# A change to a kernel

A Trainium2 kernel in raw Bass. Each change is traced through the code before it is run; then its result is given, and at the end why.

## The inputs

From the reference program:

~~~python
D_MODEL = 1024
BATCH = 1
SEQ = 1024
DEPTH = 1
D_MIX = D_MODEL
ATT_HEADS = 8
ATT_KV_HEADS = 2
ATT_HEAD_DIM = D_MIX // 16
ATT_WIDTH = ATT_HEADS * ATT_HEAD_DIM
ATT_KV_WIDTH = ATT_KV_HEADS * ATT_HEAD_DIM
WINDOW = 128
MLSTM_HEADS = 4
MLSTM_WIDTH = D_MIX - ATT_WIDTH
MLSTM_HEAD_DIM = MLSTM_WIDTH // MLSTM_HEADS
MLSTM_CHUNK = 64
QK_CONV_WIDTH = 4
IN_COLS = ATT_WIDTH + 2 * ATT_KV_WIDTH + 4 * MLSTM_WIDTH + 2 * MLSTM_HEADS
X_HEADS = 4
X_HEAD_DIM = D_MODEL // X_HEADS
MEM_LEN = 256
D_FF = 2816
FFN_CONV_WIDTH = 3
RMS_EPS = 1e-6
NEG_BIG = -1e30
CHUNK = 64
HEAD_DIM = 64
D_RWKV = 512
D_ATT = 512
D_MIX_2 = D_RWKV + D_ATT
N_RWKV_HEADS = D_RWKV // HEAD_DIM
N_ATT_HEADS = D_ATT // HEAD_DIM
LORA_W = 64
LORA_A = 64
N_LEFT_CHUNKS = 8
BAND = (N_LEFT_CHUNKS + 1) * CHUNK
REL_CLIP = 128
N_REL = CHUNK + REL_CLIP
GN_EPS = 64e-5
D_SHIFT = 4 * D_RWKV + LORA_W + LORA_A
D_IN = D_SHIFT + 4 * D_ATT
_drawn_inputs = setup_inputs
def setup_inputs(seed=0):
    out = dict(first_inputs(seed))
    for name, value in second_inputs(seed + 1).items():
        if name != "x":
            out[name + "_2"] = value
    return out
def setup_inputs(seed=0):
    import zlib
    import numpy as np
    out = dict(_drawn_inputs(seed))
    spreads = {}
    factors = {'norm_mix_g': 6.933,
     'conv_qk_b': 41.621,
     'attn_sinks': 38.528,
     'norm_xattn_g': 8.0,
     'norm_mem_g': 8.0,
     'norm_ffn_g': 3.826,
     'conv_ffn_b': 5.488,
     'norm_final_g': 2.873,
     'b_ada_2': 4.604,
     'w2_2': 5.276,
     'k_k_2': 200.0,
     'k_a_2': 17.404,
     'lnx_g_2': 12.647,
     'lnx_b_2': 64.0,
     'q_norm_g_2': 22.724,
     'k_norm_g_2': 22.964,
     'rel_bias_2': 30.922}
    for name, (base, spread) in spreads.items():
        noise = np.random.default_rng([zlib.crc32(name.encode()), seed]).standard_normal(out[name].shape)
        drawn = base * np.exp(spread * noise) if base else spread * noise
        out[name] = jnp.asarray(drawn.astype(out[name].dtype))
    for name, factor in factors.items():
        out[name] = (out[name] * factor).astype(out[name].dtype)
    return out
~~~

## The kernel

This version passes the check below. Parts that the changes do not touch are left out, as marked.

~~~python
from contextlib import ExitStack
import concourse.bass as bass
from concourse import mybir
F32 = mybir.dt.float32
F32R = mybir.dt.float32r
TOTAL = 52736
ALU = mybir.AluOpType
ACT = mybir.ActivationFunctionType
AX = mybir.AxisListType
MUL, ADD, SUB, MAX, MIN = ALU.mult, ALU.add, ALU.subtract, ALU.max, ALU.min
EH = 0.6065306597126334
SC = 0.25 * 128.0 ** -0.5
# ... lines 13 to 33 left out
class Signals:
# ... lines 35 to 49 left out
    def mark(self, engine, name):
# ... lines 51 to 238 left out
class Job:
    def __init__(self, name, w, c0, cn, count, src, ready, step, drain, N=512, K=8, cut=8, rows=128, dst=None,
                 view=None, func=ACT.Copy, scale=1.0, wait=(), half=0, base=0):
        self.name, self.w, self.c0, self.cn, self.count, self.src, self.ready = name, w, c0, cn, count, src, ready
        self.step, self.drain, self.N, self.K, self.cut, self.rows, self.dst = step, drain, N, K, cut, rows, dst
        self.view, self.func, self.scale, self.half, self.base = view or (lambda ps: ps), func, scale, half, base
# ... lines 245 to 248 left out
class Norm:
    def __init__(self, src, ready, gain, parts, free=(), T=512, bias=None, to=None, extra=()):
        self.src, self.ready, self.gain, self.hi, self.lo, self.sq = src, ready, gain, parts[0], parts[1], parts[2]
        self.to, self.squares = to or parts[3], parts[4]
        self.split, self.free, self.T, self.bias, self.extra = to is None, list(free), T, bias, list(extra)
# ... lines 254 to 257 left out
def normed(tag):
    return lambda k: [("rms.v", "lo", tag, k)]
def tables(m):
# ... lines 261 to 265 left out
    for h in range(2):
        src, ok = (m.HA0, m.HX)[h], normed(f"mix{h}")
        w = d["w_in"]
        first = (src, ok, "copy", "gemm.a") if h else (m.RAW, lambda k: [("raw.v", "lo", k)], "scaled", "gemm.v")
        job(f"aq{h}", w, 0, 128, 4, *first, scale=0.125, dst=lambda t, h=h: m.aqT[:, t, hs(h)])
# ... lines 271 to 274 left out
        job(f"mqk{h}", w, 768, 128, 8, src, ok, "conv_m", "gemm.a", cut=2, half=h, wait=[] if h else UP("pe", "raw"),
# ... lines 276 to 278 left out
        job(f"mo{h}", w, 2304, 128, 4, *first, cut=2, func=ACT.Tanh, scale=0.5,
            dst=lambda t, h=h: m.mo[:, t, hs(h)])
        job(f"out{h}", d["w_out"], 0, 128, 8, m.MX[h], lambda k, h=h: [("mix.v", "lo", h, k)], "add", "gemm.v",
            cut=4 if h else 8, dst=lambda t, h=h: m.xs[h][t], wait=lambda t: [("x", 7)], half=h)
        job(f"q{h}", d["wq"], 0, 128, 8, m.H2[h], normed(f"x{h}"), "copy", "gemm.a",
            dst=lambda t, h=h: m.qx[:, t, hs(h)], wait=UP("pe", "kv0"))
        job(f"o{h}", d["wo"], 0, 128, 8, m.H2[h], lambda k, h=h: [("cross.v", "lo", n) for n in range(4 * h, 4 * h + 4)],
            "add", "gemm.v", dst=lambda t, h=h: m.xs[h][t], half=h,
            wait=lambda t, h=h: [("gemm.v", "ev", f"out{h}", t)])
        job(f"ug{h}", d["w_up"], 0, 128, 22, m.HB, normed(f"ffn{h}"), "conv_f", "gemm.a", half=h,
            dst=lambda t: m.gf[t], wait=UP("pe", "down0" if h else "o1"))
        job(f"uu{h}", d["w_up"], 2816, 128, 22, m.HB, normed(f"ffn{h}"), "up", "gemm.v", half=h)
        job(f"down{h}", d["w_down"], 0, 128, 8, (m.ghi, m.glo), lambda k, h=h: [("ffn.v", "lo", h, k)], "add",
            "gemm.v", K=22, dst=lambda t, h=h: m.xs[h][t], half=h,
            wait=lambda t, h=h: [("gemm.v", "ev", f"o{h}", t)])
        w, src, ok = d["w_in2"], m.H2[h], normed(f"n2{h}")
# ... lines 295 to 309 left out
    job("kx", d["wkv"], 0, 128, 8, m.HM, normed("mem"), "copy", "gemm.a", N=256, dst=lambda t: m.kx[:, t, :],
        wait=UP("pe", "kv0"))
    for c in range(2):
        job(f"vx{c}", d["wkv"], 1024 + 512 * c, 512, 2, m.HM, normed("mem"), "copy", "gemm.a",
# ... lines 314 to 317 left out
    norms = {
        "mix0": Norm(m.xh[0], lambda k: [(f"xp{k // 2}", 0)], col("g_mix"), m.HA0),
        "mix1": Norm(m.xh[1], lambda k: [("xh1", 0)], col("g_mix"), m.HX, UP("v", "mix0")),
        "mem": Norm(m.memT, lambda k: [("mem", 0)], col("g_mem"), m.HM, mldone, T=256),
# ... lines 322 to 327 left out
    for h in range(2):
        free = UP("pe", ("up1", "down1")[h])
        norms[f"fin{h}"] = Norm(m.xs[h], added(f"down{h}"), col("g_fin"), m.H2[h], free, to=m.xs[h])
        norms[f"n2{h}"] = Norm(m.xs[h], lambda k, h=h: [("rms.v", "o", f"fin{h}", k)],
                               lambda k: m.gs2[:, k:k + 1], m.H2[h], [*free, ("upto", "v", f"fin{h}")],
                               bias=lambda k: m.mod[:, k:k + 1], extra=[("ada.v", "gs2")])
# ... lines 334 to 346 left out
def chain(*streams):
    rest = []
    for g in streams:
        ended = False
        while not ended:
            steps, ended = advance(g)
            if isinstance(steps, float):
                yield steps
                continue
            rest += steps
            if not ended:
                yield rest
                rest = []
    return rest
def staggered(units, depth):
    units, live = list(units), []
    while units or live:
        if units and len(live) < depth:
            live.append(units.pop(0))
# ... lines 366 to 387 left out
def work(step):
    name, *x = step
    if name == "mm":
        return [("pe", 3 * (x[5] - x[4]) * (0.227 if x[0].N == 512 else 0.12))]
# ... lines 392 to 404 left out
    if name == "rms_out":
# ... lines 406 to 421 left out
    return {
# ... lines 423 to 427 left out
        "rms_rcp": [("v", 3.4)], "hs_sq": [("a", 0.65)],
# ... lines 429 to 440 left out
class Order:
    def __init__(self, m):
# ... lines 443 to 447 left out
        self.busy, self.now, self.done = dict.fromkeys(("pe", "v", "a", "g"), 0.0), 0.0, set()
# ... lines 449 to 468 left out
    def flow(self, main, *sides):
        sides = [[self.busy["pe"], i, g, False] for i, g in enumerate(sides)]
        live = sides + ([[0.0, len(sides), main, True]] if main else [])
        while live:
            pe = self.busy["pe"]
            s = min(live, key=lambda s: (max(s[0], pe), s[1]))
            self.now = max(s[0], pe)
            Places.given = []
            try:
                steps = next(s[2])
            except StopIteration as e:
                live.remove(s)
                steps = e.value or []
            if isinstance(steps, float):
                s[0] = steps
                if s[3] or len(live) == 1:
                    self.busy["pe"] = max(pe, min(steps, *[x[0] for x in live if x is not s] or [steps]))
                continue
            end = late = ready = 0.0 if s[3] else self.now
            for step in steps:
                if step[0] == "slab" and not self.slabs[step[1]][5]:
                    self.steps.append(step)
                    continue
                chained = step[0][:3] == "ev_" or step[0] == "hs_sum"
                self.steps.append(step)
                late = max(late, self.placed(step, end if chained else ready))
                if step[0] not in ("pre_x", "pre_add", "pre_i"):
                    end = late
            for x in Places.given:
                x[2] = max([self.busy.get(e[0].split(".")[-1], late) for e in x[1]], default=late)
            if not s[3]:
                s[0] = end + 0.2
    def room(self, *needs):
# ... lines 502 to 506 left out
    def after(self, *names):
        while not self.done.issuperset(names):
            yield self.now + 0.5
    def mark(self, name):
        self.steps.append(("mark", name))
# ... lines 512 to 526 left out
    def drained(self, j, t, b, q):
        self.banks.give(b, (j.drain, "ev", j.name, t))
        if j.aside:
            i, free = self.stage.take()
            j.staged[t] = (self.m.staging[i], free, i)
            if j.name[:2] not in ("bq", "bk"):
                event = {"shift": ("shift.a", "silu") if j.name[0] == "g" else ("shift.v", "o")}.get(j.step, (j.drain, "ev"))
                self.store(i, j, t, *event, j.name, t)
        if j.step in ("conv_m", "conv_f", "shift"):
            self.conv += 1
            if j.step == "conv_m":
                self.pending += [("conv_t", j, t), ("conv_o", j, t)]
            return ("ev_" + j.step, j, t, b, q, self.conv - 1)
        return ("ev_" + j.step, j, t, b, q)
    def gemmT(self, name, first=0, count=None):
        j = self.jobs[name]
        for t in range(first, first + (j.count if count is None else count)):
            while j.aside and not self.stage.free:
                yield self.stored(True) or self.now + 0.5
            b, free = self.banks.take()
            self.tile += 1
            steps = self.stored()
            for k0 in range(0, j.K, 8):
                kn = min(8, j.K - k0)
                q = self.slab(j.w, k0, kn, j.c0 + t * 128, j.cn)
                steps.append(("slab", q))
                at = k0
                for k in range(k0, k0 + kn):
                    if (k + 1) % j.cut == 0 and k < j.K - 1 and k < k0 + kn - 1:
                        yield [*steps, ("mm", j, b, free, q, at, k + 1), *self.pending[0:1]]
                        steps, at, self.pending = [], k + 1, self.pending[1:]
                steps.append(("mm", j, b, free, q, at, k0 + kn))
            yield [*steps, self.drained(j, t, b, q)]
        self.done.add(name)
    def gemmN(self, name):
        j = self.jobs[name]
        kn = min(8, 1024 // j.cn)
        got = [self.banks.take() for _ in range(j.count)]
# ... lines 565 to 572 left out
        for t in range(j.count):
# ... lines 574 to 576 left out
            steps.append(self.drained(j, t, got[t][0], q))
        self.done.add(name)
        yield steps
    def rms(self, tag, room=lambda *needs: ()):
        n = self.norms[tag]
        yield [("rms_sq", tag)]
        yield [("rms_add", tag, 0)]
        yield [("rms_add", tag, 1), ("rms_add", tag, 2)]
        yield from room((self.banks, 1))
        b, free = self.banks.take()
        self.banks.give(b, ("rms.v", "mean", tag))
        yield [("rms_sum", tag, b, free)]
        yield from room((self.pairs, 1))
        b, free = self.pairs.take()
        steps = [("rms_rcp", tag, b, free)]
        for k in range(8):
            steps.append(("rms_out", tag, k, b))
            if k % 2 and k < 7:
                yield steps
                steps = []
        self.pairs.give(b, ("rms.v", "o", tag, 7))
        self.done.add(tag)
        return steps
    def ada(self):
        for i in range(12):
            while self.tile < 5 + 3 * i:
                yield self.now + 0.5
            yield from self.room((self.banks, 2))
            b, free = self.banks.take()
            q = self.slab(self.m.d["w_ada"], 0, 8, 256 * i, 256, False)
            self.banks.give(b, ("ada.v", "row", i))
            yield [("slab", q), ("ada_mm", i, b, free, q)]
            yield from self.room((self.banks, 1))
            b, free = self.banks.take()
            self.banks.give(b, ("ada.v", "mod", i))
            yield [("ada_t", i, b, free)]
        self.done.add("ada")
        yield [("ada_end",)]
    def window(self, n, jp):
        u = 2 * n + jp
        yield from self.after("ha", *[("ws", u - 1)] * (u > 0), *["a1"] * (n > 3))
        yield from self.room((self.pairs, 1), (self.P, 1))
        self.done.add(("ws", u))
        b, free = self.pairs.take()
        p, pfree = self.P.take()
        st = self.stat()
        self.pairs.give(b, ("win.v", "max", n, jp))
        yield [("win_s", n, jp, b, free, p, pfree, st)]
        yield [("win_x", n, jp, p, st)]
        yield [("win_p", n, jp, p, st)]
        if u:
            yield from self.after(("wt", u - 1))
        yield from self.room((self.pairs, 1), (self.PT, 1))
        self.done.add(("wt", u))
        b, free = self.pairs.take()
        self.P.give(p, ("win.pe", "t", n, jp))
        q, qfree = self.PT.take()
        self.pairs.give(b, ("win.a", "pt", n, jp), *([("win.v", "pt", n, jp)] if n else []))
        yield [("win_t", n, jp, b, free, p, q, qfree)]
        yield from self.room((self.banks, 1))
        b, free = self.banks.take()
        self.PT.give(q, ("win.pe", "o", n, jp))
        self.banks.give(b, ("win.a", "o", n, jp))
        yield [("win_o", n, jp, b, free, q)]
        self.done.add(("win", u))
    def windows(self, units):
        while units:
            yield from self.window(*units.pop(0))
    def attended(self):
        yield from self.after(*[("win", u) for u in range(16)])
        self.done.add("att")
        yield [("mark", "att")]
    def gate_logs(self):
        for h in range(2):
            yield from self.after(f"gate{h}", "ha")
            yield [("gates_log", h)]
    def gates(self):
        yield from self.after("g")
        yield from self.room((self.pairs, 1))
        b, free = self.pairs.take()
        self.pairs.give(b, ("gates.v", "m"))
        yield [("gates_f", b, free)]
        yield [("gates_scan", b)]
        yield [("gates_max",)]
        yield [("gates_exp",)]
        yield from self.room((self.banks, 1))
        b, free = self.banks.take()
        self.banks.give(b, ("gates.v", "mc"))
        yield [("gates_t", b, free)]
        self.done.add("gates")
    def mlstm(self, *heads):
        for h in heads:
            yield from self.after("att", "gates")
            for first, second, e, f in (("ml_e", "ml_q", ("ml.v", "e", h), ("ml.v", "dec", h)),
                                        ("ml_s", "ml_k", ("ml.v", "sc", h), ("ml.a", "kt", h))):
                for name, event in ((first, e), (second, f)):
                    yield from self.room((self.pairs, 1))
                    b, free = self.pairs.take()
                    self.pairs.give(b, event)
                    yield [(name, h, b, free)]
                    if name == "ml_e":
                        yield [("ml_x", h)]
            for c in range(8):
                yield from self.room((self.banks, 1 + (c < 7)))
                b, free = self.banks.take()
                b2, free2 = self.banks.take() if c < 7 else (None, None)
                if c < 7:
                    self.banks.give(b2, ("ml.v", "C", h, c))
                yield [("ml_c", h, c, b, free, b2, free2)]
                self.banks.give(b, ("ml.v", "h", h, c))
                yield [("ml_h", h, c, b)]
            yield from self.room((self.pairs, 1))
            b, free = self.pairs.take()
            self.pairs.give(b, ("ml.v", "mix", h))
            yield [("ml_o", h, b, free)]
    def begun(self):
        j, held = self.jobs["aq0"], []
        p, free = self.pairs.take()
        for t in range(4):
            b, bfree = self.banks.take()
            q = self.slab(j.w, 0, 8, j.c0 + 128 * t, 128)
            self.tile += 1
# ... lines 699 to 707 stand in the diff
            self.P.give(i, ha)
        for i in range(2):
            self.PT.give(i, ha)
        self.done.add("ha")
        yield [("mark", "ha"), ("alibi",)]
        yield from self.after("mix1")
    def flagged(self, name, *steps):
        self.done.add(name)
        yield list(steps)
    def cross(self, n):
        b, free = self.pairs.take()
        p, pfree = self.P.take()
        st = self.stat()
        self.pairs.give(b, ("cross.a", "x", n))
        yield [("cross_s", n, b, free, p, pfree, st)]
        b, free = self.pairs.take()
        self.P.give(p, ("cross.pe", "t", n))
        q, qfree = self.PT.take()
        self.pairs.give(b, ("cross.a", "pt", n), ("cross.v", "pt", n))
        yield [("cross_t", n, b, free, p, q, qfree)]
        b, free = self.pairs.take()
        self.PT.give(q, ("cross.pe", "o", n))
        self.pairs.give(b, ("cross.v", "lo", n))
        return [("cross_o", n, b, free, q)]
    def ffn(self, half):
        for t in range(23):
            if t < 22:
                yield from self.gemmT(f"ug{half}", t, 1)
            if t:
                yield from self.gemmT(f"uu{half}", t - 1, 1)
    def last_norms(self, h):
        rest = yield from self.rms(f"fin{h}")
        again = self.rms(f"n2{h}")
        yield [*rest, ("mark", f"fin{h}"), *next(again)]
        return (yield from again)
    def head_norm(self, tag, places):
        s = self.heads[tag]
        n = len(s.src)
        yield from self.room((places, 1))
        b, bfree = places.take()
        for j in range(n):
            yield [("hs_sq", tag, j), ("hs_sum", tag, j, b, bfree)]
        places.give(b, ("hs.v", "mean", tag) if not s.l2 else ("hs.a", "root", tag))
        yield [("hs_fin", tag, b)]
        yield from self.room((places, 1))
        b, free = places.take()
        places.give(b, ("hs.v", "rr", tag))
        yield [("hs_t", tag, b, free)]
        for j in range(n):
            yield from self.room((places, 1))
            b, free = places.take()
            places.give(b, ("hs.v", "o", tag, j))
            yield [("hs_o", tag, j, b, free)]
        self.done.add(tag)
        return []
    def norm_qk(self, h, j):
        tag, m = f"qk{h}{j}", self.m
        yield from self.after(f"bk{h}{j}")
        got = [self.jobs[f"{name}{h}{j}"] for name in ("bq", "bk")]
        tl = [g.staged[0][0] for g in got]
        before = f"qk{h}{j - 1}" if j else "qk03" if h else "kk0"
        self.heads[tag] = Scaling(tl, lambda i: [("gemm.a", "ev", got[i].name, 0)],
                                  [("hs.pe", "o", before, 1 if h or j else 3)],
                                  lambda i: m.col(("qng", "kng")[i]), tl, 480, late=[("shift.v", "qng")])
        yield (yield from self.head_norm(tag, self.eight))
        for i in range(2):
            self.store(got[i].staged[0][2], got[i], 0, "hs.v", "o", tag, i)
    def norms_qk(self, h):
        for j in range(4):
            yield from self.norm_qk(h, j)
        self.done.add(f"qk{h}")
    def projs(self, h):
        for j in range(4):
            for name in ("bq", "bk", "bg"):
                yield from self.gemmT(f"{name}{h}{j}")
        yield from self.gemmN(f"av{h}2")
    def say(self, *steps):
        yield list(steps)
    def band(self, j, n):
        if n == 2 and 0 < j < 3:
            yield [("band_load", j + 1)]
        u = 8 * j + n
        if u:
            yield from self.after(("s", u - 1))
        yield from self.room((self.pairs, 1 + (n > 3)), (self.P, 2))
        self.done.add(("s", u))
        got = [self.pairs.take() for _ in range(1 + (n > 3))]
        banks = [(2 * got[a * (n > 3)][0] + a * (n < 4), got[a * (n > 3)][1]) for a in range(2)]
        p = [self.P.take() for _ in range(2)]
# ... lines 797 to 804 left out
        for a in range(2):
            if u + a:
                yield from self.after(("t", 2 * u + a - 1))
            yield from self.room((self.pairs, 1), (self.PT, 1))
# ... lines 809 to 813 left out
            self.done.add(("t", 2 * u + a))
# ... lines 815 to 818 left out
        self.done.add(("band", j, n))
        self.pairs.give(b, ("band.v", "y", j, n))
        yield [("band_y", j, n, b)]
    def lane(self, units):
        yield from self.after("open")
        while units:
            yield from self.band(*units.pop(0))
    def lora(self, half, places):
        yield [("lora_t", half)]
        for j in range(4):
            yield from self.room((places, 2))
# ... lines 830 to 834 left out
            self.done.add(("lora", half, j))
    def prepare(self, half, places):
        yield from self.room((places, 1))
        b, free = places.take()
        for j in range(4):
            yield from self.after(("lora", half, j))
# ... lines 841 to 844 left out
    def pre(self, cp):
# ... lines 846 to 856 left out
        def one(step, *release):
            yield from self.room((P8, 2))
            yield [use2(step, *release)]
        yield [("g_load", cp)]
        for i in range(3):
            yield from self.room((P8, 1))
# ... lines 863 to 866 left out
        self.done.add(("read", cp))
# ... lines 868 to 870 left out
        for l in range(5):
            yield from one(("pre_up", cp, l), "pre.v", "X", cp, l)
            if l < 4:
                yield from one(("pre_turn", cp, l), "pre.v", "T", cp, l)
            yield from one(("pre_add", cp, l), "pre.v", "TT", cp, l)
        self.done.add(("pre", cp))
    def seq(self, cp):
        P8 = self.eight
        yield from self.room((P8, 1))
        yb, yfree = P8.take()
        for par in range(2):
            yield from self.room((P8, 2))
# ... lines 883 to 886 left out
            yield from self.room((P8, 1))
# ... lines 888 to 893 left out
        self.done.add(("state", cp))
    def puts_out(self, cp):
        P8 = self.eight
        yield from self.after(("state", cp))
# ... lines 898 to 900 left out
        yield [("seq_var", cp)]
        yield [("seq_norm", cp)]
        yield [("seq_gain", cp)]
        yield from self.room((P8, 1))
        b, free = P8.take()
        P8.give(b, ("seq.v", "yr", cp))
        yield [("seq_out", cp, b, free)]
        self.done.add(("seq", cp))
    def pres(self):
        yield from self.after("prep0", "gemm0")
        for cp in range(8):
            if cp > 1:
                yield from self.after(("seq", cp - 2))
            if cp == 4:
                yield from self.after("prep1", "g1")
            yield from self.pre(cp)
    def seqs(self):
        yield from self.after(("pre", 0))
        yield [("seq_0",)]
        for cp in range(8):
            yield from self.after(("pre", cp))
            yield from self.seq(cp)
    def outs(self):
        for cp in range(8):
            yield from self.puts_out(cp)
    def rotated(self, half):
        if not half:
            yield (yield from self.last_norms(1))
            yield [("spill", 1), ("mark", "spill"), ("consts",)]
            for i in range(8):
                self.stage.give(i, ("spill", 1), ("upto", "a", "spill"), ("upto", "v", "spill"))
            self.split_pairs()
            self.done.add("consts")
            yield from self.after("k0")
        else:
            yield from self.after(("seq", 2), "k1", "qk1")
        yield (yield from self.head_norm(f"kk{half}", self.eight))
        yield from self.after(f"r{half}")
        yield from self.prepare(half, self.eight)
        self.done.add(f"prep{half}")
        if half:
            for i in range(2):
                self.P.give(3 + i, ("hs.pe", "o", "kk1", 3), ("lora.pe", 1, 3), ("prep.v", "9", 1, 3))
                self.PT.give(2 + i, ("hs.pe", "o", "kk1", 3), ("lora.pe", 1, 3), ("upto", "v", "gemm1"))
    def lora_of(self, half):
        if half:
            yield from self.after("lo1", "clear", ("read", 3))
        else:
            yield from self.after("consts", "lo0")
        yield from self.lora(half, self.eight)
    def clear(self):
        while len(self.stage.free) < 8:
            yield self.stored(True) or self.now + 0.5
        self.staged = {i: free for i, free, _ in self.stage.free}
        self.jobs["r1"].wait = lambda t: list(self.staged[t])
        self.done.add("clear")
    def opens(self):
        self.wall = len(self.slabs)
        assert self.wall % NSLOT == 0
        yield [("mark", "gemm1"), ("load_av",), ("band_load", 0), ("band_load", 1)]
        yield from self.after(("state", 3))
        freed = dict(self.banks.take() for _ in range(4))
        for i in (2, 3):
            self.pairs.give(i, *freed[2 * i], *freed[2 * i + 1])
        for i in range(3):
            self.P.give(i, ("seq.pe", "kv", 3, 1))
        for i in range(2):
            self.PT.give(i, ("upto", "pe", "gemm1"))
        self.done.add("open")
    def split_pairs(self):
        self.eight = Places([])
        for _ in range(2):
            i, free = self.pairs.take()
            for b in range(2):
                self.eight.give(2 * i + b, *free)
    def compose(self):
        self.emit(("load",))
        for k in range(8):
            self.emit(("raw", k), *[("rms_add", "mix0", i) for i in {5: [0], 7: [1, 2]}.get(k, [])])
        self.busy.update(pe=14.0, v=25.0, a=24.0)
# ... lines 981 to 990 stand in the diff
        self.mark("parts")
        self.run(T("out0"))
        self.emit(("mem_load",))
        self.together(T("out1"), chain(self.rms("mem"), self.rms("x0")))
        self.mark("kv0")
        self.together(chain(T("kx"), N("vx0"), N("vx1")), self.rms("x1"))
        self.mark("kv")
        self.run(T("q0"))
        self.mark("q0")
        kv = ("upto", "pe", "kv")
        self.P, self.PT = Places([]), Places([])
        for i in range(2):
            self.P.give(i, kv)
            self.PT.give(i, kv)
        self.together(T("q1"), staggered([self.cross(n) for n in range(4)], 2), 2)
        self.mark("q1")
        self.together(T("o0"), staggered([self.cross(n) for n in range(4, 8)], 2), 2)
        self.mark("o0")
        self.together(T("o1"), self.rms("ffn0"))
        self.mark("o1")
        self.conv = 0
        self.run(self.ffn(0))
        self.mark("up0")
        self.together(T("down0"), self.rms("ffn1"))
        self.mark("down0")
        self.run(self.ffn(1))
        self.mark("up1")
        self.together(T("down1"), self.last_norms(0), 1.5)
        self.mark("down1")
        self.emit(("spill", 0), ("mun",))
        self.conv = 0
        self.stage = Places([])
        self.flow(chain(T("lo0"), T("k0"), T("r0"), T("v0"), T("g0"), self.projs(0)),
                  self.rotated(0), self.lora_of(0), chain(self.after("kk0"), self.norms_qk(0)))
        self.mark("gemm0")
        self.done.add("gemm0")
        self.pairs, self.P, self.PT = Places([]), Places([]), Places([])
        units = [(j, n) for j in range(4) for n in range(8)]
        self.flow(chain(self.projs(1), T("g1"), T("lo1"), self.clear(), T("r1"), self.after(("read", 3)), T("k1"), T("v1"), self.opens()),
                  self.seqs(), self.pres(), self.outs(), self.rotated(1), self.lora_of(1), self.norms_qk(1),
                  *[self.lane(units) for _ in range(3)])
        self.mark("rec")
        self.banks = self.eight
        for i, free, _ in self.pairs.free:
            for b in range(2):
                self.banks.give(2 * i + b, *free)
        self.emit(*[("fin_part", 0, k, "rec") for k in range(8)])
        fin = T("fin0")
        self.emit(*next(fin), ("back", 0), ("back", 1))
        self.together(fin, ([("fin_part", 1, k, "rec")] for k in range(8)), 1)
        self.run(T("fin1"))
        self.emit(("end",))
def tensor_program(pe, w, m, S, o):
    on, at, bank, pair, cs = S.on, S.at, m.bank, m.pair, m.cs
    def transpose(out, in_):
        n = in_.shape[0]
        return pe.transpose(out, in_, m.I[0:n, 0:n])
    def mm(j, b, free, q, ka, kb):
        _, k0, kn, _, cn, _ = o.slabs[q]
        out = bank(b)[0:j.rows, 0:j.N]
        whi, wlo = m.slot_hi(q % NSLOT, kn, cn), m.slot_lo(q % NSLOT, kn, cn)
        hi, lo = j.src[0:2]
        w.wait_ge(*at("split.v", q))
        if ka == 0:
            for e in S.each(free):
                w.wait_ge(*e)
        for k in range(ka, kb):
            for e in S.each(j.ready(k)):
                w.wait_ge(*e)
            pe.matmul(out, whi[:, k - k0, :], hi[k], start=(k == 0), stop=False)
            pe.matmul(out, whi[:, k - k0, :], lo[k], start=False, stop=False)
            i = pe.matmul(out, wlo[:, k - k0, :], hi[k], start=False, stop=(k == j.K - 1))
        if kb == k0 + kn:
            i.then_inc(*on("gemm.pe", q))
    def mmN(j, got, q, ka, kb):
        _, k0, kn, _, cn, _ = o.slabs[q]
        whi, wlo = m.slot_hi(q % NSLOT, kn, cn), m.slot_lo(q % NSLOT, kn, cn)
        w.wait_ge(*at("split.v", q))
        for t, (b, free) in enumerate(got):
            out = bank(b)[:, 0:cn]
# ... lines 1071 to 1082 left out
    def rms_sum(tag, b, free):
# ... lines 1084 to 1087 left out
        w.wait_ge(*at("rms.v", "add", tag, 2))
        pe.matmul(bank(b)[:, 0:n.T], cs("ones"), n.sq[0], start=True, stop=True).then_inc(*on("rms.pe", "sum", tag))
    def ada_mm(n, b, free, q):
        view = m.slot_raw(q % NSLOT, 8, 256)
        w.wait_ge(*at(f"slot{q % NSLOT}", q))
        w.wait_ge(*at("ada.a", "c"))
# ... lines 1094 to 1100 left out
    def ada_t(n, b, free):
        ps = half(n % 2)
        w.wait_ge(*at("ada.v", "row", n))
        for e in S.each(free):
            w.wait_ge(*e)
        pe.matmul(bank(b)[ps, 0:4], m.arow, m.I[:, 0:128:32], start=True, stop=True).then_inc(*on("ada.pe", "t", n))
# ... lines 1107 to 1287 left out
    def band_s(j, n, banks, p, st):
# ... lines 1289 to 1292 left out
        for _, free in banks:
# ... lines 1294 to 1390 left out
    def pre_up(cp, l, got):
        r = m.per[cp % 2]
        w.wait_ge(*(at("pre.v", "T", cp, l - 1, 1) if l else at("pre.v", "T", cp)))
        blocks(got, both(r["AR"]), head(r["KN"])).then_inc(*on("pre.pe", "up", cp, l))
    def pre_add(cp, l, got):
        r = m.per[cp % 2]
        w.wait_ge(*at("pre.v", "X", cp, l, 1))
        blocks(got, head(r["KN"][:, 512:1024]), head(r["TT"])).then_inc(*on("pre.pe", "add", cp, l))
# ... lines 1399 to 1461 left out
    do = dict(mark=lambda name: S.mark("pe", name), mm=mm, mmN=mmN, rms_sum=rms_sum, ada_mm=ada_mm, ada_t=ada_t, win_s=win_s,
# ... lines 1463 to 1471 left out
def vector_program(v, w, m, S, o):
    on, at, bank, pair, small = S.on, S.at, m.bank, m.pair, m.small
    split = [0]
    def slab(q):
        limit = min(q + 3, o.wall if q < o.wall else len(o.slabs))
        while split[0] < limit:
            p = split[0]
            split[0] += 1
            _, _, kn, _, cn, parts = o.slabs[p]
# ... lines 1481 to 1485 left out
    def raw(k):
        hi, lo, _, to, _ = m.RAW
        def low(i):
            w.wait_ge(*at("raw.a", "hi", i))
            v.tensor_tensor(lo[i], to[i], hi[i].bitcast(F32), SUB).then_inc(*on("raw.v", "lo", i))
        w.wait_ge(*at("cols", 0))
        w.wait_ge(*at(f"xp{k // 2}", 0))
        v.tensor_scalar(to[k], m.xh[0][k], m.col("g_mix", k), None, MUL).then_inc(*on("raw.v", "g", k))
# ... lines 1494 to 1497 left out
    def ev_scaled(j, t, b, q):
        w.wait_ge(*at("gemm.pe", q))
        w.wait_ge(*at("raw.v", "inv"))
        v.scalar_tensor_tensor(out=j.dst(t), in0=bank(b), scalar=j.scale, in1=m.tmp, op0=MUL, op1=MUL).then_inc(
# ... lines 1502 to 1572 left out
    def ev_out(j, t, b, q):
# ... lines 1574 to 1576 left out
        w.wait_ge(*at("ada.v", "mod", 11))
        v.scalar_tensor_tensor(out=out, in0=bank(b), scalar=m.mod[:, 16 + t:17 + t], in1=out, op0=MUL,
                               op1=ADD).then_inc(*on("gemm.v", "ev", j.name, t))
    def rms_add(tag, i):
        n = o.norms[tag]
        part = lambda k, c: n.squares[:, k * n.T:(k + c) * n.T]
        if i < 2:
            w.wait_ge(*at("rms.a", "sq", tag, 4 * i + 3))
            v.tensor_tensor(part(4 * i, 2), part(4 * i, 2), part(4 * i + 2, 2), ADD).then_inc(*on("rms.v", "add", tag, i))
        else:
            w.wait_ge(*at("rms.v", "add", tag, 1))
            v.tensor_tensor(part(0, 2), part(0, 2), part(4, 2), ADD).then_inc(*on("rms.v", "add4", tag))
            w.wait_ge(*at("rms.v", "add4", tag))
            v.tensor_tensor(part(0, 1), part(0, 1), part(1, 1), ADD).then_inc(*on("rms.v", "add", tag, 2))
    def rms_sum(tag, b, free):
        n = o.norms[tag]
        w.wait_ge(*at("rms.pe", "sum", tag))
        v.tensor_scalar(n.sq[0], bank(b)[:, 0:n.T], 1.0 / 1024, 1e-6, MUL, ADD).then_inc(*on("rms.v", "mean", tag))
    def rms_rcp(tag, b, free):
        n = o.norms[tag]
        w.wait_ge(*at("rms.a", "root", tag))
        for e in S.each(free):
            w.wait_ge(*e)
        v.reciprocal(pair(b)[:, 0:n.T], n.sq[0]).then_inc(*on("rms.v", "inv", tag))
        if tag == "mix0":
            w.wait_ge(*at("rms.v", "inv", tag))
            v.tensor_copy(m.tmp, pair(b)[:, 0:512]).then_inc(*on("raw.v", "inv"))
    def rms_out(tag, k, b):
        n = o.norms[tag]
        def low(i):
            w.wait_ge(*at("rms.a", "hi", tag, i))
            v.tensor_tensor(n.lo[i], n.to[i], n.hi[i].bitcast(F32), SUB).then_inc(*on("rms.v", "lo", tag, i))
        w.wait_ge(*at("cols", 0))
        w.wait_ge(*at("rms.v", "inv", tag))
        for e in S.each([*n.free, *n.extra]):
            w.wait_ge(*e)
        v.scalar_tensor_tensor(out=n.to[k], in0=n.src[k], scalar=n.gain(k), in1=pair(b)[:, 0:n.T], op0=MUL,
                               op1=MUL).then_inc(*on("rms.v", "o", tag, k))
# ... lines 1615 to 1618 left out
    def ada_mm(n, b, free, q):
        w.wait_ge(*at("gemm.pe", q))
        if n:
            w.wait_ge(*at("ada.pe", "t", n - 1))
        v.tensor_copy(m.arow, bank(b)[:, 0:64]).then_inc(*on("ada.v", "row", n))
    def ada_t(n, b, free):
        ps, t = half(n % 2), n // 2 * 4
        w.wait_ge(*at("ada.pe", "t", n))
        w.wait_ge(*at("cols", 0))
        v.tensor_tensor(m.mod[ps, t:t + 4], bank(b)[ps, 0:4], m.col("b_ada", t, 4)[ps, :], ADD).then_inc(*on("ada.v", "mod", n))
    def ada_end():
        w.wait_ge(*at("ada.v", "mod", 11))
        v.tensor_scalar(m.gs2, m.mod[:, 8:16], 1.0, None, ADD).then_inc(*on("ada.v", "g1"))
        w.wait_ge(*at("ada.v", "g1"))
        v.tensor_tensor(m.gs2, m.gs2, m.col("g_n2", 0, 8), MUL).then_inc(*on("ada.v", "gs2"))
    def stats(st, G):
        return [small[:, 128 + 32 * st + k * G:128 + 32 * st + (k + 1) * G] for k in range(4)]
    def win_s(n, jp, b, free, p, pfree, st):
# ... lines 1637 to 1647 left out
        for g in range(4):
            i = v.tensor_tensor_reduce(out=P[:, g, :], in0=s[:, g, :], in1=bias[:, g, :], scale=-1.0, scalar=3e38, op0=ADD,
# ... lines 1650 to 1676 left out
    def gates_scan(b):
        iR, _, bR, mR, c1, wi = m.R
# ... lines 1679 to 1766 left out
    def cross_s(n, b, free, p, pfree, st):
        P, s = v3(m.Pv2[p], 4), v3(pair(b), 4)
        mx, nm, sm, _ = stats(st, 4)
# ... lines 1770 to 1819 left out
    def band_s(j, n, banks, p, st):
# ... lines 1821 to 1824 left out
        for a in range(2):
# ... lines 1826 to 1828 left out
            v.tensor_tensor_reduce(out=m.Pv3[i][:, 0:W], in0=m.PS[:, 512 * b:512 * b + W],
                                   in1=m.BTs[j % 2][:, 640 * (a + 1) - W:640 * (a + 1)], scale=-1.0, scalar=3e38,
# ... lines 1831 to 1917 left out
    def pre_kn(cp, got):
        KN = m.per[cp % 2]["KN"]
# ... lines 1920 to 1931 left out
    def pre_t0(cp):
# ... lines 1933 to 1935 left out
        v.tensor_tensor(h8(r["KN"][:, 0:512]), h8(r["M"]), bc(m.I64, 8), ADD).then_inc(*on("pre.v", "T", cp))
    def pre_up(cp, l, got):
        w.wait_ge(*at("pre.pe", "up", cp, l))
        w.wait_ge(*(at("pre.pe", "add", cp, l - 1) if l else at("pre.pe", "v", cp)))
# ... lines 1940 to 1942 left out
    def pre_turn(cp, l, got):
        w.wait_ge(*at("pre.pe", "turn", cp, l))
        for a in range(2):
            T = heads(m.per[cp % 2]["KN"][:, 0:512], a)
            w.wait_ge(*(at("pre.v", "T", cp, l - 1, a) if l else at("pre.v", "T", cp)))
            v.tensor_tensor(T, h4(bank(got[a][0])[:, 0:256]), T, ADD).then_inc(*on("pre.v", "T", cp, l, a))
    def pre_add(cp, l, got):
        w.wait_ge(*at("pre.pe", "add", cp, l))
# ... lines 1951 to 2011 left out
    def fin_part(h, k, mark):
# ... lines 2013 to 2015 left out
    do = dict(mark=lambda name: S.mark("v", name), slab=slab, raw=raw, ev_scaled=ev_scaled, ev_gate=ev_gate, ev_add=ev_add, ev_swish=ev_swish,
              ev_conv_m=ev_conv_m, conv_o=conv_o, ev_conv_f=ev_conv_f, ev_up=ev_up, ev_shift=ev_shift, ev_out=ev_out, rms_add=rms_add,
              rms_sum=rms_sum, rms_rcp=rms_rcp, rms_out=rms_out, ada_mm=ada_mm, ada_t=ada_t, ada_end=ada_end, win_s=win_s, win_t=win_t,
# ... lines 2019 to 2027 left out
def scalar_program(a, w, m, S, o):
# ... lines 2029 to 2033 left out
    def slab(q):
        limit = min(q + 3, o.wall if q < o.wall else len(o.slabs))
        while split[0] < limit:
            p = split[0]
            split[0] += 1
            _, _, kn, _, cn, parts = o.slabs[p]
# ... lines 2040 to 2043 left out
    def ev_copy(j, t, b, q):
# ... lines 2045 to 2047 left out
        src = j.view(bank(b)[0:j.rows, 0:j.cn if j.cn != 128 or j.name.startswith("av") else j.N])
        a.activation(j.dst(t), src, j.func, scale=j.scale).then_inc(*on("gemm.a", "ev", j.name, t))
    def ev_swish(j, t, b, q):
# ... lines 2051 to 2053 left out
        a.activation(j.dst(t), bank(b), ACT.Tanh, scale=0.5).then_inc(*on("gemm.a", "tanh", j.name, t))
# ... lines 2055 to 2059 left out
    def raw(k):
        hi, n = m.RAW[0], o.norms["mix0"]
        w.wait_ge(*at(f"xp{k // 2}", 0))
        a.activation(n.sq[k], n.src[k], ACT.Square).then_inc(*on("rms.a", "sq", "mix0", k))
        w.wait_ge(*at("raw.v", "g", k))
        a.activation(hi[k], m.RAW[3][k], ACT.Copy).then_inc(*on("raw.a", "hi", k))
# ... lines 2066 to 2069 left out
    def conv_t(j, t):
        w.wait_ge(*at("conv.v", "tap", j.name, t, 3))
        w.wait_ge(*at("gemm.v", "ev", "mo0", 3))
        if j.half or t:
            w.wait_ge(*at("conv.v", "o", *((j.name, t - 1) if t else ("mqk0", 7))))
        a.activation(m.tmp, j.dst(t), ACT.Tanh, scale=0.5).then_inc(*on("conv.a", "tanh", j.name, t))
# ... lines 2076 to 2097 left out
    def rms_sq(tag):
# ... lines 2099 to 2101 left out
        for k in range(8):
            for e in S.each(n.ready(k)):
                w.wait_ge(*e)
            a.activation(n.sq[k], n.src[k], ACT.Square).then_inc(*on("rms.a", "sq", tag, k))
    def rms_sum(tag, b, free):
        n = o.norms[tag]
        w.wait_ge(*at("rms.v", "mean", tag))
        a.activation(n.sq[0], n.sq[0], ACT.Sqrt).then_inc(*on("rms.a", "root", tag))
    def rms_out(tag, k, b):
        n = o.norms[tag]
        if n.bias:
            w.wait_ge(*at("rms.v", "o", tag, k))
            a.activation(n.to[k], n.to[k], ACT.Identity, bias=n.bias(k)).then_inc(*on("rms.a", "bias", tag, k))
            w.wait_ge(*at("rms.a", "bias", tag, k))
        if n.split:
            w.wait_ge(*at("rms.v", "o", tag, k))
            a.activation(n.hi[k], n.to[k], ACT.Copy).then_inc(*on("rms.a", "hi", tag, k))
    def ada_c():
# ... lines 2120 to 2122 left out
        i.then_inc(*on("ada.a", "c"))
    def stats(st, G):
        return [small[:, 128 + 32 * st + k * G:128 + 32 * st + (k + 1) * G] for k in range(4)]
    def win_x(n, jp, p, st):
# ... lines 2127 to 2131 left out
        for g in range(4):
            i = a.activation(P[:, g, :], P[:, g, :], ACT.Exp, bias=nm[:, g:g + 1], scale=-1.0, accum_out=sm[:, g:g + 1])
# ... lines 2134 to 2150 left out
    def gates_log(h):
# ... lines 2152 to 2158 left out
        a.activation(x, x, ACT.Exp, bias=m.col("gexp")[0:8, :], scale=-1.0).then_inc(*on("gates.a", "exp", h))
        w.wait_ge(*at("gates.a", "exp", h))
        a.activation(x, x, ACT.Ln, bias=1.0).then_inc(*on("gates.a", "ln", h))
    def gates_exp():
        iR, fR, bR, mR, c1, wi = m.R
        w.wait_ge(*at("gates.v", "m"))
        a.activation(fR, mR, ACT.Exp, scale=-1.0).then_inc(*on("gates.a", "em"))
# ... lines 2166 to 2173 left out
    def ml_k(h, b, free):
# ... lines 2175 to 2178 left out
        for c in range(8):
            sl = slice(c * 128, (c + 1) * 128)
            i = a.activation(m.Pv[h % 2][:, sl], pair(b)[:, sl], ACT.Copy, scale=m.mc[:, 1, c, h:h + 1])
# ... lines 2182 to 2192 left out
    def cross_s(n, b, free, p, pfree, st):
        P, s = v3(m.Pv2[p], 4), v3(pair(b), 4)
        mx, nm, sm, _ = stats(st, 4)
        w.wait_ge(*at("cross.v", "neg", n))
        for g in range(4):
            i = a.activation(P[:, g, :], s[:, g, :], ACT.Exp, bias=nm[:, g:g + 1], scale=1.0 / 16, accum_out=sm[:, g:g + 1])
# ... lines 2199 to 2210 left out
    def hs_sq(tag, j):
# ... lines 2212 to 2215 left out
        a.activation(m.hsq, s.src[j], ACT.Square, scale=s.col(j) if s.l2 else 1.0).then_inc(*on("hs.a", "sq", tag, j))
# ... lines 2217 to 2226 left out
    def band_x(j, n, a_, p, st):
        P = m.Pv3[p][:, 0:128 * min(5, n + 1)]
        _, nm, sm, _ = stats(st, 2)
        w.wait_ge(*at("band.v", "max", j, n, a_))
        a.activation(P, P, ACT.Exp, bias=nm[:, a_:a_ + 1], scale=-1.0, accum_out=sm[:, a_:a_ + 1]).then_inc(
# ... lines 2232 to 2248 left out
    def prep_a(half, j):
# ... lines 2250 to 2254 left out
        a.activation(C, B, ACT.Exp, scale=EH).then_inc(*on("prep.a", "6", half, j))
        w.wait_ge(*at("prep.v", "5", half, j))
        a.activation(B, B, ACT.Exp, scale=-EH).then_inc(*on("prep.a", "7", half, j))
        a.activation(A, A, ACT.Exp, scale=-EH).then_inc(*on("prep.a", "8", half, j))
# ... lines 2259 to 2293 left out
    def fin_part(h, k, mark):
        for e in ("pe", "v", "a"):
            for x in S.upto(e, mark):
                w.wait_ge(*x)
        a.activation(m.OP2[h][0][k], m.src2[h][k], ACT.Copy).then_inc(*on("fin.a", "hi", h, k))
    do = dict(mark=lambda name: S.mark("a", name), load=load, slab=slab, raw=raw, ev_scaled=ev_scaled, ev_copy=ev_copy, ev_swish=ev_swish,
              ev_conv_m=ev_conv_m, conv_t=conv_t, ev_conv_f=ev_conv_f, ev_up=ev_up, ev_shift=ev_shift, ev_out=ev_out, rms_sq=rms_sq,
              rms_sum=rms_sum, rms_out=rms_out, ada_c=ada_c, win_x=win_x, win_t=win_t, win_o=win_o, gates_f=gates_f,
# ... lines 2302 to 2308 left out
def gpsimd_program(g, w, m, S, o):
# ... lines 2310 to 2337 left out
    do = dict(mark=lambda name: S.mark("g", name), load=load, prep_a=prep_a, prep_b=prep_b, seq_gain=seq_gain)
# ... lines 2339 to 2341 left out
def sync_program(sp, w, m, S, o):
# ... lines 2343 to 2348 left out
    def load_x1():
        sp.dma_start(v3(m.f32(X0 + 4096, 4096), 8), d["xT"][:, 512:1024].rearrange("(k p) n -> p k n", p=128)).then_inc(
            *on("xh1", 0, by=16))
    def slab(q):
        limit = min(q + 4, o.wall if q < o.wall else len(o.slabs))
        while fetched[0] < limit:
            p = fetched[0]
            fetched[0] += 1
            wt, k0, kn, c0, cn, _ = o.slabs[p]
# ... lines 2358 to 2383 left out
    def spill(h):
        w.wait_ge(*at("rms.v", "o", f"fin{h}", 7))
# ... lines 2386 to 2448 left out
    do = dict(mark=lambda name: S.mark("sp", name), load=load, load_x1=load_x1, slab=slab, alibi=alibi, gates_f=gates_f,
# ... lines 2450 to 2455 left out
def build(nc, d):
    with ExitStack() as ctx:
        m = Memory(nc, ctx, d)
        S = Signals(lambda name: ctx.enter_context(nc.semaphore(name.replace(".", "_"))))
# ... lines 2460 to 2465 left out
        def _(eng):
            tensor_program(eng, Once(eng), m, S, o)
        @block.vector
        def _(eng):
            vector_program(eng, Once(eng), m, S, o)
        @block.scalar
        def _(eng):
            scalar_program(eng, Once(eng), m, S, o)
        @block.gpsimd
        def _(eng):
            gpsimd_program(eng, Once(eng), m, S, o)
        @block.sync
        def _(eng):
            sync_program(eng, Once(eng), m, S, o)
def host_layout(inputs):
    import numpy as np
    f = {k: np.asarray(v) for k, v in inputs.items()}
    def colv(v, k):
        return v.reshape(k, 128).T
# ... lines 2485 to 2553 left out
    return {
        "xT": f["x"][0].T, "memT": f["mem"][0].T, "cols": s, "rows": rows, "cst": cst, "alibi": alibi,
# ... lines 2556 to 2560 left out
def kernel(**inputs):
# ... lines 2562 to 2574 left out
    return _np.ascontiguousarray(r.results[0]["out"].T)[None]
~~~

## The check

Each version is built for the chip and then run in the instruction-level simulator with its race detector on. The run must end, and the outputs must be finite and agree with the reference within bounds. A version can fail by a data race, a semaphore race, a deadlock, NaN or inf, wrong values, a read of memory that it has not written, or a refusal by the build. The simulator fills memory that was never written with NaN and refuses most reads of bytes that still belong to an earlier tile.

## Change 1, to the kernel above

~~~diff
--- before.py
+++ after.py
@@ -699,9 +699,14 @@
             held.append((j, t, b, q))
             yield [("slab", q), ("mm", j, b, bfree, q, 0, 8), *([("rms_sum", "mix0", 2 * p, free)] if t == 1 else [])]
         self.pairs.give(p, ("rms.v", "o", "mix0", 7))
-        yield [("rms_rcp", "mix0", p, []), *[self.drained(*x) for x in held], *[("rms_out", "mix0", k, p) for k in range(8)],
-               ("mark", "mix0"), ("ada_c",), ("load_x1",)]
-        self.done.update(("aq0", "normed"))
+        yield [("rms_rcp", "mix0", p, []), *[self.drained(*x) for x in held], ("load_x1",)]
+        self.done.add(("scale", p))
+    def scaled(self):
+        yield from self.after(("scale", 0))
+        for k in range(0, 8, 2):
+            yield [("rms_out", "mix0", k, 0), ("rms_out", "mix0", k + 1, 0)]
+        self.done.add("normed")
+        yield [("mark", "mix0"), ("ada_c",)]
     def opened(self):
         ha = ("upto", "pe", "ha")
         for i in range(3):
@@ -981,10 +986,10 @@
         T, N = self.gemmT, self.gemmN
         self.P, self.PT = Places([]), Places([])
         units = [(n, jp) for n in range(8) for jp in range(2)]
-        self.flow(chain(self.begun(), T("ak0"), T("mo0"), self.flagged("raw", ("mark", "raw")), N("av0"), T("gate0"), T("mqk0"), N("mv0"),
+        self.flow(chain(self.begun(), T("ak0"), T("mo0"), self.flagged("raw", ("mark", "raw")), self.after("normed"), N("av0"), T("gate0"), T("mqk0"), N("mv0"),
                         self.opened(), T("aq1"), T("ak1"), N("av1"), self.flagged("a1"), T("gate1"), T("mqk1"), N("mv1"), T("mo1"),
                         self.flagged("g", ("mark", "g"))),
-                  self.gates(), self.gate_logs(), self.ada(), chain(self.after("normed"), self.rms("mix1", self.room)), *[self.windows(units) for _ in range(3)], self.attended(),
+                  self.scaled(), self.gates(), self.gate_logs(), self.ada(), chain(self.after("normed"), self.rms("mix1", self.room)), *[self.windows(units) for _ in range(3)], self.attended(),
                   self.mlstm(0, 2), self.mlstm(1, 3))
         self.mark("ml")
         self.emit(("x_again",), ("mix_parts", 0), ("mix_parts", 1))
~~~

### Trace

1. The diff, hunk by hunk.
- Hunk 1: `begun` drops the eight `("rms_out", "mix0", k, p)` steps, `("mark", "mix0")` and `("ada_c",)`. It keeps `rms_rcp`, the four drains and `("load_x1",)`, and sets `("scale", p)` in place of `"aq0"` and `"normed"`. The new stream `scaled` emits `rms_out` for k = 0..7 with pair 0, then the mark and `ada_c`. Touched: `m.xh[0]`, `m.xh[1]`, `m.HA0`, PSUM pair p, `xh1`, `rms.v`, `rms.a`, `ada.a`.
- Hunk 2: the main chain gains `self.after("normed")` before `N("av0")`; `self.scaled()` becomes the first side stream.

2. Is p equal to 0? `scaled` waits on `("scale", 0)` and passes the literal 0, while `begun` sets `("scale", p)` from `p, free = self.pairs.take()`. If p were another number, `after` would yield for ever while the order is composed. The constructor of `Places` and the initial list of pairs are left out. This is the first `pairs.take()` in the printed flow, since the side streams that take pairs wait on `"g"`, `"ha"`, `"att"` or `"normed"`. The index cannot be confirmed from the printed lines, and no finding rests on it.

3. Does the dropped flag `"aq0"` starve a stream? The printed `after` calls in this flow name `"ha"`, `"a1"`, `"gate{h}"`, `"g"`, `"att"`, `"gates"`, `"mix1"`, `"normed"`, `("scale", 0)` and the window tuples. `"aq0"` is not among them, and `"normed"` is still set, now by `scaled`.

4. The new order in `flow`. `begun` yields `rms_rcp`, the four drains and `load_x1`. A yield is returned before the next line runs, so `self.done.add(("scale", p))` executes on the following advance of the chain, together with the first step of `T("ak0")`. After that `scaled` interleaves with `mo0`: trip k = 0 emits outputs 0 and 1, k = 2 emits 2 and 3, k = 6 emits 6 and 7. So `load_x1` now stands before every `rms_out` of mix0 in the step list, where it used to stand after the mark.

5. Does the early `load_x1` overwrite something that `rms_out` still needs? The printed function is `sp.dma_start(v3(m.f32(X0 + 4096, 4096), 8), d["xT"][:, 512:1024]...).then_inc(*on("xh1", 0, by=16))`, with no wait. The sync engine runs only its own handlers, and its `do` table holds `mark`, `load`, `load_x1`, `slab`, `alibi`, `gates_f` in the printed part. In the old order the DMA was likewise unguarded by vector events, apart from the waits inside earlier `slab` fetches. The four `slab` steps of `begun` precede it in both versions, so its place in the sync queue is unchanged. `rms_out` reads `m.xh[0]`, the first half, while the DMA fills the 4096 words at `X0 + 4096`. The sync program has the same waits up to that DMA, which closes the question.

6. Is pair 0 held until the last output? `self.pairs.give(p, ("rms.v", "o", "mix0", 7))` still happens in `begun`, now before the eight steps are placed. A stream that took pair p between the give and `"normed"` would place a wait on an event later in the order. The takers are `window` (after `"ha"`), `gates` (after `"g"`), `mlstm` (after `"att"`) and `rms("mix1")` (after `"normed"`). `"ha"` is set in `opened`, behind `self.after("normed")` in the chain. No taker arrives early, and the give's event orders any later writer behind output 7.

7. Inputs of `rms_out`. It waits `("rms.v", "inv", tag)` and reads `pair(0)[:, 0:512]`, written by the reciprocal in `rms_rcp`. The copy into `m.tmp` is also on the vector engine, so no second engine touches that bank. `ak0` and `mo0` write banks from `self.banks`, as in the held `aq0` tiles that already lived beside pair p. The operands are unchanged and legal, one PSUM tensor input.

8. Does `rms_out` overwrite `m.RAW` while `ak0` and `mo0` read it? `mo0` takes `*first`, which for h = 0 is `m.RAW`; the `ak0` line is left out. `rms_out` writes `n.to`, `n.hi`, `n.lo` of `m.HA0`, with `n.free` empty. In the old order these writes came before the matmuls of `mo0`, whose drain multiplies by `m.tmp` (the inverse) and so needs the unnormalised parts intact. `RAW`'s hi and lo parts therefore cannot share bytes with those of `HA0`. A shared `to` is written in `raw` and last read by `low` on the vector engine and by the scalar copy, both finished before the `aq0` matmuls whose drains precede `scaled`.

9. The mark `"mix0"` and the norm of mix1. `UP("v", "mix0")` is mix1's `free`. `scaled` runs `self.done.add("normed")` and yields the mark in the same advance, so the mark is appended before `rms("mix1")` or `av0` can emit a step. The vector mark now also covers any `ak0` or `mo0` drains placed before it, which only strengthens the wait. Those drains wait on `gemm.pe` events of matmuls placed earlier.

10. Can `av0` or `gate0` wait on an event placed later? For `mqk0` the ready list is `normed("mix0")`, the events `("rms.v", "lo", "mix0", k)`, and all eight outputs are in the list before `after("normed")` releases. The tail of `rms_out` that calls `low` is left out and unchanged. In `chain`, a float from `after` is passed on by `if isinstance(steps, float): yield steps`, and `flow` advances `self.busy["pe"]` for the main stream, so `scaled` gets its turns and the composition ends.

11. Does `ada_mm` now precede `ada_c`? `ada` starts at `self.tile >= 5`, which holds from the first tile of `ak0` (four tiles in `begun`, plus one). The tensor `ada_mm` does `w.wait_ge(*at("ada.a", "c"))`, and `ada_c` is now placed after four trips of `scaled`. So `ada_mm` 0 can be placed first, and the tensor engine stalls until the scalar engine reaches `ada_c`. A cycle needs a scalar instruction before `ada_c` that depends on `ada_mm` or on tensor work behind it. The vector `ada_mm` waits `("gemm.pe", q)` for that very slab before its copy to `m.arow`, and it sits in the vector queue in step order.

12. Following that chain. After the first `ak0` tile, `tile` is 5 and `("scale", 0)` is set. `scaled` has index 0 and emits k = 0, 1, then is rescheduled at `end + 0.2`, where `end` lies after the vector backlog of reciprocal and four drains. `ada` is polling at `now + 0.5` steps, so it becomes due earlier than the second trip of `scaled` and emits `ada_mm` 0, provided `room((self.banks, 2))` allows it. The body of `room` is left out; the four banks were given back by the drains, and `scaled` needs three more trips that each queue behind vector work, while the banks free as the drains end. The vector queue then holds `ada_mm` 0 ahead of a later `rms_out`, for example k = 6, 7. The scalar `rms_out` waits `("rms.v", "o", "mix0", k)` and stands before `ada_c`. The cycle closes: tensor `ada_mm` waits for scalar `ada_c`, which stands behind scalar `rms_out` 7, which waits for vector `rms_out` 7, which stands behind vector `ada_mm`, which waits for the tensor `ada_mm`. The Trainium skill, PSUM — Partial Sum Buffer, states that the scalar and vector queues are strict FIFO, so neither can step past its wait. No `after` in `ada` guards `ada_c`.

13. Weighing. The memory questions of steps 5 to 10 close on printed lines. The open fault is the cycle of step 12, which needs only that `ada_mm` 0 is placed before the last trip of `scaled`; the timings in `room` and `placed` decide this and are left out, but `tile` reaches 5 exactly when `scaled` begins. Once so placed, the hang occurs on every schedule. The forecast is a deadlock, with a pass if `room` delays `ada` past the fourth trip.

Verdict before the run: it deadlocks (chance of passing: 27 in 100).

### Result

The version deadlocked.

~~~text
DeadlockException: Deadlock detected!
simulate(): machine quiescent with 29 timeline(s) still parked — deadlock:
  core 0 I-14888: parked on SemWait { wait: SyncWait { sync_type: semaphore, id: 102, ant_name: Some("gemm_pe"), wait_mode: sem_ge_imm, wait_value: Some(6), wait_reg: None }, receive_overhead_ns: 7 }
  core 0 I-191: parked on SemWait { wait: SyncWait { sync_type: semaphore, id: 108, ant_name: Some("ada_a"), wait_mode: sem_ge_imm, wait_value: Some(1), wait_reg: None }, receive_overhead_ns: 12 }
  core 0 I-19450: parked on SemWait { wait: SyncWait { sync_type: semaphore, id: 106, ant_name: Some("gemm_v"), wait_mode: sem_ge_imm, wait_value: Some(6), wait_reg: None }, receive_overhead_ns: 8 }
[cut]
~~~

## Trying a fix

Step 12 found it: ada_mm precedes ada_c. I-191 on ada_a 1 fits the tensor engine; I-14888 on gemm_pe 6 is likely vector ada_mm; I-19450 on gemm_v 6 likely a scalar drain before ada_c. The list is cut. Gating ada on "normed" restores the order, leaving ada_c's place.

~~~diff
--- before.py
+++ after.py
@@ -599,4 +599,5 @@
         return steps
     def ada(self):
+        yield from self.after("normed")
         for i in range(12):
             while self.tile < 5 + 3 * i:
~~~

`scaled` sets "normed" and yields `ada_c` in one advance, so every `ada_mm` is now placed behind `ada_c`, and the wait on ada.a 1 has no tensor work to come before it. The slab total is unchanged, only its order moves. Remaining risks are several ada units placed close together and a race of outputs with `ak0` or `mo0` in left-out buffers. Both look small, since banks are given back at once. Chance of passing: 84 in 100.

The patched version passed the check.

The run confirms that placing `ada_mm` behind "normed" removes the deadlock; the patched version was not run on a chip. The patch cures the fault. The try is wrong that the wait on ada.a 1 has no tensor work before it: `ada_c` still stands behind scalar steps that depend on earlier matmuls, but no longer behind any that depend on `ada_mm`. It gives up placing `ada` units among the four trips of `scaled`. Another place to mend is the yield of `begun`, with `("ada_c",)` before `("load_x1",)`; no run tested that alone. The pairings of I-14888 and I-19450 guess partly at left-out lines.

## Why change 1 failed

The rule comes from the code and from the Trainium skill, PSUM — Partial Sum Buffer: each engine issues its steps in list order and the scalar and vector queues are strict FIFO, so `ada_mm` may stand before `ada_c` only if no scalar step ahead of `ada_c` depends on `ada_mm` or on a step queued behind it. Before the change, `begun` emitted `ada_c` while `tile` was 4, below the 5 that `ada` awaits. The waits are explicit semaphores in the program, so a chip would hang too (not run).

The trace in hindsight. Steps 11 and 12 decided it. Step 12 closed the cycle through scalar `rms_out` 7, but the message shows a wait on `gemm_v` at 6, likely an earlier scalar wait on the first `mo0` drain: four `aq0` drains and one of `ak0` come before it.

Step 2 is false in "no finding rests on it": steps 4, 7 and 12 take p to be 0. Step 7 is false in "no second engine touches that bank": the tensor `rms_sum` writes bank `2 * p`, ordered by `rms.pe`, `rms.v` and `rms.a` events.

The failing run settles step 2 (p is 0, since composition ended) and step 13 (`room` did not delay `ada` enough). Steps 2, 8, 10 and 12 rested on left-out lines: `Places`, the `ak0` job, the tail of `rms_out`, `room` and `placed`. Step 13 is therefore false in saying that steps 5 to 10 close on printed lines. The hang left the memory checks of steps 5 to 9 unconfirmed; the patched version, which keeps `scaled` beside `mo0`, passed with the race detector on and bears out their findings that nothing is overwritten too early.

To carry over. When a step that raises an event moves later in a composed list of raw Bass steps, find each step that waits for the event and check what gates its placement. A tile counter does not keep the waiter behind the producer, and in-order queues can then close a cycle.
